# A change to a kernel

A Trainium2 kernel in raw Bass. Each change is traced through the code before it is run; then its result is given, and at the end why.

## The inputs

From the reference program:

~~~python
D_MODEL = 1024
BATCH = 1
SEQ = 1024
DEPTH = 1
D_MIX = D_MODEL
POOL_WIDTH = D_MIX // 4
POOL_WINDOWS = (2, 4, 8, 16)
N_POOL_GROUPS = len(POOL_WINDOWS)
POOL_GROUP_DIM = POOL_WIDTH // N_POOL_GROUPS
SSD_WIDTH = D_MIX - POOL_WIDTH
SSD_HEAD_DIM = 64
SSD_HEADS = SSD_WIDTH // SSD_HEAD_DIM
SSD_GROUPS = 4
SSD_HEADS_PER_GROUP = SSD_HEADS // SSD_GROUPS
SSD_STATE = 128
SSD_CONV = 4
SSD_CHUNK = 128
SSD_CONV_DIM = SSD_WIDTH + 2 * SSD_GROUPS * SSD_STATE
IN_PROJ_DIM = POOL_WIDTH + SSD_WIDTH + SSD_CONV_DIM + SSD_HEADS
N_EXPERT_GROUPS = 4
EXPERTS_PER_GROUP = 8
N_EXPERTS = N_EXPERT_GROUPS * EXPERTS_PER_GROUP
TOP_K = 2
EXPERT_FF = 512
MOE_BLOCK = 128
NORM_EPS = 1e-6
N_MIXERS = 4
HEAD_DIM = 64
N_Q_HEADS = D_MODEL // HEAD_DIM
N_KV_HEADS = 4
GQA_GROUP = N_Q_HEADS // N_KV_HEADS
ATTN_Q_DIM = N_Q_HEADS * HEAD_DIM
ATTN_KV_DIM = N_KV_HEADS * HEAD_DIM
ATTN_IN_DIM = ATTN_Q_DIM + 2 * ATTN_KV_DIM
SWA_WINDOW = 128
SWA_BLOCK = 128
MOBA_BLOCK = 256
def setup_inputs(seed=0):
    out = dict(first_inputs(seed))
    for name, value in second_inputs(seed + 1).items():
        if name != "x":
            out[name + "_2"] = value
    return out
def setup_inputs(seed=0):
    import zlib
    import numpy as np
    out = dict(_drawn_inputs(seed))
    spreads = {}
    factors = {'b_group': 6.06,
     'b_router': 4.984,
     'norm_mix_2': 5.799,
     'norm_ffn_2': 4.076,
     'swa_sinks_2': 31.464}
    for name, (base, spread) in spreads.items():
        noise = np.random.default_rng([zlib.crc32(name.encode()), seed]).standard_normal(out[name].shape)
        drawn = base * np.exp(spread * noise) if base else spread * noise
        out[name] = __import__('jax').numpy.asarray(drawn.astype(out[name].dtype))
    for name, factor in factors.items():
        out[name] = (out[name] * factor).astype(out[name].dtype)
    return out
~~~

## The kernel

This version passes the check below. Parts that the changes do not touch are left out, as marked.

~~~python
from contextlib import ExitStack, contextmanager
import concourse.bass as bass
from concourse import mybir
import numpy as np
ALU = mybir.AluOpType
ACT = mybir.ActivationFunctionType
AX = mybir.AxisListType
F32 = mybir.dt.float32
F32R = mybir.dt.float32r
I32 = mybir.dt.int32
P = 128
T = 1024
D = 1024
KT = D // P
# ... lines 15 to 17 left out
EARLY = 2
CONV = 4
HEADS, HD, GROUPS, STATE = 12, 64, 4, 128
HPG = HEADS // GROUPS
CH = 128
NCH = T // CH
EG, EPG = 4, 8
NE = EG * EPG
FF = 512
TOK = 32
CT = P // TOK
EARLY = 3
NGRP = -(-(2 * T // TOK + NE - 1) // CT)
NTAB = NGRP * CT + CT
# ... lines 32 to 37 stand in the diff
Q_HEADS, KV_HEADS = 16, 4
FFT = 2816 // P
FF_DOWN, FF_LAST = 4, 6
ORDER = (4, 5, 6, 7, 0, 1, 2, 3)
EPS = 1e-6
BIG = 3.0e38
ROUND = 1.5 * 2.0 ** 23
MOD_FIRST = 6
CREDIT = 400
FIRST = ((0, 0), (0, 1), (0, 2), (0, 3), (0, 4), (1, 0), (1, 1), (1, 2), (1, 3), (1, 4)) + tuple((h, k) for k in range(5, KT) for h in range(2))
LAG = 4
COLS = {}
_at = 0
for _n, _w in (("b_ada", 48), ("conv_w", CONV_T * CONV), ("conv_b", CONV_T), ("d_skip", SSD_T),
# ... lines 52 to 54 left out
    COLS[_n] = slice(_at, _at + _w)
    _at += _w
NCOLS = _at
CONSTS = {}
_at = 0
for _n, _w in (("ident", P), ("ones", P), ("upto", P), ("pool_first", 32), ("pool_inv", 2), ("before", P),
               ("iota8", 8), ("iota128", P), ("group_steps", NGRP), ("tokid", NT),
               ("prio", NE), ("rank_at", NE)):
    CONSTS[_n] = slice(_at, _at + _w)
    _at += _w
NCONST, NEARLY = _at, CONSTS["before"].start
class Lane:
# ... lines 67 to 70 left out
    def start(self, eng):
        self.e = eng
        eng.sem_inc(self.sem, CREDIT)
# ... lines 74 to 76 left out
    def __call__(self, ins, name=None):
# ... lines 78 to 98 left out
class Stage:
    def __init__(self, nc, name, counts, marks):
        self.nc, self.name, self.counts, self.marks = nc, name, counts, marks
        self.ctx, self.sems, self.open = ExitStack(), [], False
# ... lines 103 to 108 left out
    def __exit__(self, *a):
        self.ctx.close()
    def sb(self, name, shape, dt=F32):
        return self.ctx.enter_context(self.nc.sbuf_tensor(f"{self.name}_{name}", shape, dt))
    def ps(self, name, shape, dt=F32):
        return self.ctx.enter_context(self.nc.psum_tensor(f"{self.name}_{name}", shape, dt))
    def sem(self, name):
        self.sems.append(self.ctx.enter_context(self.nc.semaphore(f"{self.name}_{name}")))
# ... lines 117 to 124 left out
class Steps:
# ... lines 126 to 128 left out
    def start(self, e, eng):
        for n in self.owner[eng]:
            e.sem_inc(self.sem[n], self.lead)
    def done(self, ins, name):
        ins.then_inc(self.sem[name], 1)
    def skip(self, e, name):
        e.sem_inc(self.sem[name], 1)
    def wait(self, e, name, step):
        e.wait_ge(self.sem[name], step + (self.lead + 1))
class Gemm:
    def __init__(self, st, kt=KT, psum=True, given=None, name="w"):
# ... lines 140 to 148 left out
        self.s_loaded = [st.sem(f"{name}_loaded{b}") for b in range(2)]
# ... lines 150 to 153 left out
    def load(self, sp, i, base, b, src, kt=KT):
        sp.wait_ge(self.s_split, 2 * i + (base + b + 1))
        sp.dma_start(self.raw[:, b, 0:kt * P], src).then_inc(self.s_loaded[b], 16)
    def split(self, pool, i, base, b, kt=KT):
        raw, hi, lo = (x[:, b, 0:kt * P] for x in (self.raw, self.hi, self.lo))
        pool.wait_ge(self.s_loaded[b], 16 * i + 16 * (base // 2 + 1))
        pool.wait_ge(self.s_mult, 2 * i + (base + b + 1))
        pool.nop(nofuse=True)
# ... lines 162 to 164 left out
    def first(self, sp=None, by=None, srcs=()):
        for b in range(2):
            if sp:
                sp.dma_start(self.raw[:, b, :], srcs[b]).then_inc(self.s_loaded[b], 16)
            if by:
                if b == 0:
                    by.sem_inc(self.s_split, 2)
                by.wait_ge(self.s_loaded[b], 16)
                by.nop(nofuse=True)
                by.tensor_copy(self.hi[:, b, :], self.raw[:, b, :]).then_inc(self.s_first, 1)
                by.wait_ge(self.s_first, b + 1)
                by.tensor_tensor(self.lo[:, b, :], self.raw[:, b, :], self.hi[:, b, :].bitcast(F32), ALU.subtract).then_inc(self.s_split, 1)
    def after_first(self, pool):
        pool.wait_ge(self.s_split, 4)
        pool.sem_inc(self.s_hi, 2)
    def mult(self, pe, i, base, b, xh, xl, kt=KT, hs=(0, HALF), before=None, to=None):
        pe.wait_ge(self.s_split, 2 * i + (base + b + 3))
        pe.wait_ge(self.s_emptied, 2 * i + (base + b + 1))
        for h in hs:
            o = self.acc[b][:, h:h + HALF] if to is None else self.acc[b][:, to:to + HALF]
            for k in range(kt):
                if before and h == hs[0]:
                    before(k)
                for t, (w, x) in enumerate(((self.hi, xh), (self.hi, xl), (self.lo, xh))):
# ... lines 189 to 197 left out
class PerPair:
    def __init__(self, st, name, per=1):
        self.sem, self.per = st.sem("p_" + name), per
    def start(self, e):
        e.sem_inc(self.sem, 2 * self.per)
# ... lines 203 to 215 left out
class Kernel:
    def __init__(self, nc, ins, out, counts, marks):
        self.nc, self.ins, self.out, self.counts, self.marks = nc, ins, out, counts, marks
# ... lines 219 to 227 left out
    def build(self, upto=None):
        nc = self.nc
        with ExitStack() as ctx:
            sb = lambda n, s, d=F32: ctx.enter_context(nc.sbuf_tensor(n, s, d))
# ... lines 232 to 236 left out
            self.x = sb("x_res", [P, KT, T])
            x_at = nc.sbuf_base - 4 * KT * T
            self.s_xout = ctx.enter_context(nc.semaphore("x_out"))
            self.xt_dram = nc.dram_tensor("xt_scratch", (P, KT, T), F32).ap()
            self.acs_dram = nc.dram_tensor("acs_scratch", (NCH, HEADS, CH), F32).ap()
            self.h_dram = nc.dram_tensor("h_scratch", (T, D), F32).ap()
            self.xs_dram = nc.dram_tensor("xs_scratch", (KT // 2, P, T), F32).ap()
            self.blk_dram = nc.dram_tensor("blk_scratch", (8, 7, P, HALF), F32).ap()
            self.a_dram = nc.dram_tensor("a_scratch", (FF_LAST, P, T), F32).ap()
            self.y_dram = nc.dram_tensor("y_scratch", (NGRP * P, D), F32).ap()
            with nc.sbuf_tensor("xh_mix", [P, KT, T], F32R) as self.xh, nc.sbuf_tensor("xl_mix", [P, KT, T], F32R) as self.xl:
# ... lines 248 to 253 stand in the diff
                self.places = nc.alloc_sbuf_tensor_at("places", [P, NPAIR + RING, 2 * D], F32, offset=x_at)
                self.hot_r = nc.alloc_sbuf_tensor_at("hot_r", [P, FF // P * D], F32R, offset=x_at + 4 * KT * D)
                self.raw = self.places[:, NPAIR:, :]
                self.mixer_out()
            with self.weights:
                self.weights.sb("room", [P, FF // P // 2 + RING, 2 * D])
                self.wup = self.places[:, 0:KT // 2, :].rearrange("p a (b d) -> p (a b) d", b=2)
                self.wdown = self.places[:, KT // 2:NPAIR, :].rearrange("p a (b d) -> p (a b) d", b=2)
                self.xg, self.idx = self.weights.sb("xg", [P, D]), self.weights.sb("idx", [P, 1], I32)
                self.s_idx, self.s_g = self.weights.sem("idx"), self.weights.sem("gathered")
                self.gate2 = self.weights.sb("gate2", [P, YW])
# ... lines 265 to 271 stand in the diff
    def col(self, name, k=0, n=1):
        a = COLS[name].start + k
        return self.cols[:, a:a + n]
    def const(self, name, rows=P):
        at = CONSTS[name]
        if at.start >= NEARLY:
            return self.late[0:rows, at.start - NEARLY:at.stop - NEARLY]
        return self.consts[0:rows, at]
    def rstd(self, st, sq_sum, total, rstd, name="rstd", after=None):
        def pe(e):
            after(e)
# ... lines 283 to 285 left out
        def dve(e):
            st.wait(e, st.pe, name + "_sum")
            st.dve(e.tensor_scalar(rstd[:, :], total[:, :], 1.0 / D, EPS, ALU.mult, ALU.add))
# ... lines 289 to 294 left out
    def scale_split(self, st, rstd, scale, shift, tmp, rstd_name):
        lanes = {0: st.dve, 1: st.dve if shift is not None else st.pool}
        def lo(e, k):
            st.wait(e, st.act, f"hi{k}")
            hi, out, t = self.xh[:, k, :].bitcast(F32), self.xl[:, k, :], tmp[:, k % 4, :]
            if shift is None:
                ins = e.tensor_tensor(out, t, hi, ALU.subtract)
            else:
                ins = e.scalar_tensor_tensor(out, t, shift[:, k:k + 1], hi, ALU.add, ALU.subtract)
# ... lines 304 to 345 left out
    def modulation(self, st, wa, silu_c, s_wa, first, trips, per=3):
        s_ada = st.sem("ada")
        def load(e, i):
            for k in range(per):
                e.wait_ge(s_ada, per * i + (k + 1))
                e.dma_start(wa[k], self.ins["w_ada"][per * i + (first + k)]).then_inc(s_wa[k], 16)
        def dve(e, i):
            for k in range(per):
                e.wait_ge(s_wa[k], 16 * i + 16)
                e.scalar_tensor_tensor(wa[k], wa[k], 1.0, silu_c[:, :], ALU.mult, ALU.mult,
                                       accum_out=self.mod[:, bass.ds(per * i + (first + k), 1)]).then_inc(s_ada, 1)
        def finish(e):
            e.wait_ge(s_ada, per + per * trips)
            ts = slice(first, 48)
            b = self.cols[:, COLS["b_ada"].start + first:COLS["b_ada"].start + 48]
            st.dve(e.tensor_tensor(self.mod[:, ts], self.mod[:, ts], b, ALU.add))
            st.dve.settle()
            one = slice(8, 16) if first == 0 else slice(32, 40)
            st.dve(e.tensor_scalar(self.mod[:, one], self.mod[:, one], 1.0, None, ALU.add), "mod")
        return load, dve, finish, s_ada
    def mixer_in(self):
        ins, nc = self.ins, self.nc
# ... lines 368 to 371 left out
        self.xbc = self.keep.enter_context(nc.sbuf_tensor("xbc", [P, CONV_T, T], F32))
        self.dt_tok, self.acs_tok = (self.keep.enter_context(nc.sbuf_tensor(n, [P, NCH * HEADS], F32)) for n in ("dt_tok", "acs_tok"))
        x = self.x
        order = [t for k in range(KT) for t in (KT + k, k)] + [2 * KT, 2 * KT + 1, 46, 47]
        with self.stage("in") as st:
            g = Gemm(st)
            raw = st.sb("raw", [P, 2, PAD + T])
# ... lines 379 to 382 left out
            wa_own = st.sb("wa", [P, D])
# ... lines 384 to 387 left out
            silu_c, rbc, junk = wrk[:, 1, 0:D], wrk[:, 0, 0:T], self.acc_sq
# ... lines 389 to 394 left out
            halves = [slice(h * HALF, (h + 1) * HALF) for h in range(2)]
# ... lines 396 to 400 left out
            W = ins["w_in"]
# ... lines 402 to 406 left out
            with st.block() as blk:
                @blk.sync
                def _(e):
# ... lines 410 to 415 left out
                    def weights(b):
                        e.dma_start(g.raw[:, b, :], W[b]).then_inc(g.s_loaded[b], 16)
# ... lines 418 to 434 left out
                    for b in range(2):
                        g.load(e, 0, 2, b, W[2 + b])
                    st.wait(e, st.act, f"raw{NT - 1}")
                    e.dma_start(self.xt_dram, x[:, :, :]).then_inc(self.s_xout, 16)
                    e.wait_ge(self.s_xout, 16)
                    st.wait(e, st.dve, "scaled%d%d" % FIRST[-1])
                    with e.Fori(0, N_SILU) as i:
                        g.load(e, i, 4, 0, W[2 * i + 4])
                        ada_load(e, i)
                        g.load(e, i, 4, 1, W[2 * i + 5])
                    e.dma_start(wpool[:, :, :], ins["w_pool"]).then_inc(s_wp, 16)
                    for n in range(4 + 2 * N_SILU, LAST - 1):
                        g.load(e, 0, *side(n), W[n])
# ... lines 448 to 450 left out
                    g.load(e, 0, *side(LAST - 1), W[LAST - 1])
                    e.wait_ge(s_acs, 16)
                @blk.gpsimd
                def _(e):
                    st.pool.start(e)
                    g.first(by=e)
# ... lines 457 to 463 left out
                def _(e):
                    st.pe.start(e)
                    e.sem_inc(g.s_mult, 2)
# ... lines 467 to 478 left out
                    def product(b, h, k):
                        for t, (w, v) in enumerate(((g.hi, self.xh), (g.hi, self.xl), (g.lo, self.xh))):
# ... lines 481 to 503 left out
                    with e.Fori(0, N_SILU - 1) as i:
                        for b in range(2):
                            g.mult(e, i, 2, b, self.xh, self.xl)
                    for n in range(CONV_T, U + 1):
                        g.mult(e, 0, *side(n), self.xh, self.xl)
# ... lines 509 to 515 left out
                    g.mult(e, 0, *side(U + 1), self.xh, self.xl)
# ... lines 517 to 524 left out
                    for j in range(POOL_T):
                        g.mult(e, 0, *side(V + j), self.xh, self.xl)
# ... lines 527 to 535 left out
                    for n in range(V + POOL_T, LAST):
                        g.mult(e, 0, *side(n), self.xh, self.xl)
                @blk.scalar
                def _(e):
# ... lines 540 to 552 left out
                    def roots(q):
                        st.wait(e, st.dve, f"inv{q}")
                        c = slice(NB * q, NB * q + NB)
# ... lines 556 to 639 left out
                def _(e):
                    st.dve.start(e)
                    e.sem_inc(g.s_emptied, 2)
                    e.sem_inc(s_ada, 4)
                    st.dve(e.memset(raw[:, :, 0:PAD], 0.0), "zeros")
                    e.wait_ge(s_cols, 32)
                    ones = slice(KT, 2 * KT)
# ... lines 647 to 654 left out
                    def inverse(q):
                        c = slice(NB * q, NB * q + NB)
                        st.wait(e, st.act, f"sq{NB * q + NB - 1}")
                        st.dve(e.tensor_scalar(root[:, c], sums[:, c], 1.0 / D, EPS, ALU.mult, ALU.add))
# ... lines 659 to 664 left out
                    def biased(k):
                        e.wait_ge(s_first_ada, 2 * k + 2)
                        c = slice(k, KT + k + 1, KT)
# ... lines 668 to 674 left out
                    def low(n):
                        h, k = FIRST[n]
                        st.wait(e, st.act, f"hi{h}{k}")
                        st.dve(e.scalar_tensor_tensor(self.xl[:, k, halves[h]], tmp[n % 4], self.mod[:, k:k + 1],
# ... lines 679 to 761 left out
                    for j in range(POOL_T):
# ... lines 763 to 775 left out
                        for half, src in ((0, s), (1, r)):
                            rows = slice(64 * half, 64 * half + 64)
                            first = self.consts[rows, CONSTS["pool_first"].start + 16 * j:CONSTS["pool_first"].start + 16 * j + 16]
# ... lines 779 to 789 left out
    def ssd(self):
        ins, xbc, zs = self.ins, self.xbc, self.zs
        keep = lambda n, shape: self.keep.enter_context(self.nc.sbuf_tensor(n, shape, F32))
        self.member, self.member_t, self.w_first = keep("member", [P, SSD_T, 32]), keep("member_t", [P, SSD_T, P]), keep("w_first", [P, 2, D])
        self.s_member, self.s_w_first = (self.keep.enter_context(self.nc.semaphore(n)) for n in ("member_loaded", "w_first_loaded"))
        with self.stage("ssd") as st:
# ... lines 796 to 824 left out
            with st.block() as blk:
# ... lines 826 to 856 left out
                def _(e):
# ... lines 858 to 873 left out
                    def outputs(c):
# ... lines 875 to 879 left out
                        for w, x, last in ((xdt, m[b], False), (state, ce[c % 3], True)):
                            wait(e, "ce" if last else "m", c)
# ... lines 882 to 992 left out
    def mixer_out(self):
        x, acc, ins = self.x, self.acc_sq, self.ins
        xbc, zs, Q = self.xbc, self.zs, T // 4
        R = EG + NE
        with self.stage("mixout") as st:
# ... lines 998 to 1008 left out
            first = [(h, k) for k in range(KT) for h in range(2)]
            halves = [slice(h * HALF, (h + 1) * HALF) for h in range(2)]
            y = lambda h, j: xbc[:, SSD_T + j, halves[h]]
            with st.block() as blk:
                @blk.sync
                def _(e):
                    for b in range(2):
                        e.sem_inc(g.s_loaded[b], 16)
# ... lines 1017 to 1022 left out
                    for n in range(IN_MIXER):
# ... lines 1024 to 1030 left out
                        e.dma_start(self.raw[:, self.place(o, p), :], self.expert_pair(o, p)).then_inc(self.s_w[p], 16)
# ... lines 1032 to 1046 left out
                def _(e):
                    st.pe.start(e)
                    e.sem_inc(g.s_mult, 2)
# ... lines 1050 to 1104 left out
                def _(e):
# ... lines 1106 to 1112 left out
                    e.dma_start(x[:, :, :], self.xt_dram).then_inc(s_x, 16)
# ... lines 1114 to 1116 left out
                    for k in range(KT):
# ... lines 1118 to 1121 left out
                        e.dma_start(self.xt_dram[:, k, :], x[:, k, :]).then_inc(self.s_spill, 16)
                @blk.vector
                def _(e):
                    st.dve.start(e)
                    e.sem_inc(g.s_emptied, 2)
                    e.sem_inc(g.s_split, 2)
# ... lines 1128 to 1136 left out
                    def low(h, j):
                        st.wait(e, st.act, f"hi{h}{j}")
                        st.dve(e.tensor_tensor(self.xl[:, POOL_T + j, halves[h]], y(h, j), self.xh[:, POOL_T + j, halves[h]].bitcast(F32), ALU.subtract), f"lo{h}{j}")
# ... lines 1140 to 1170 left out
    def route(self):
        ins, nc, x = self.ins, self.nc, self.x
        R, NB = EG + NE, NGRP + 2
        with self.stage("route") as st:
            HBUF, HELD = 6, RING + 2
            HTOK = RING_AT - HBUF // 2
            htok = lambda t: self.raw[:, HTOK + t % HBUF // 2, t % 2 * D:(t % 2 + 1) * D]
# ... lines 1178 to 1181 left out
            turned = [st.ps(f"turned{b}", [P, D]) for b in range(2)]
# ... lines 1183 to 1188 left out
            W = {}
            def buf(name, *shape):
                n = int(np.prod(shape))
                if name not in W and n >= P and taken["at"] + n <= FF // P * D:
                    W[name] = spare[:, taken["at"]:taken["at"] + n]
                    taken["at"] += n
                elif name not in W:
                    W[name] = st.sb(name, [P, n])
                a = W[name][:, 0:n]
# ... lines 1198 to 1211 left out
            with st.block() as blk:
                @blk.sync
                def _(e):
                    e.dma_start(self.late[:, :], ins["consts"][:, NEARLY:NCONST]).then_inc(s_late, 16)
                    for n in range(IN_MIXER, RING + AHEAD):
                        o, p = n // NPAIR, n % NPAIR
                        at = self.place(o, p)
# ... lines 1219 to 1223 left out
                        if n >= RING:
                            e.wait_ge(self.s_copied[n - RING], 2)
# ... lines 1226 to 1230 left out
                    e.wait_ge(self.s_spill, 16 * KT)
                @blk.gpsimd
                def _(e):
# ... lines 1234 to 1236 left out
                    st.pool(e.tensor_copy(before_r, self.const("before")), "exact")
# ... lines 1238 to 1245 left out
                    e.indirect_dma_start(out=self.xg[:, :], out_offset=None, in_=self.h_dram,
                                         in_offset=bass.IndirectOffsetOnAxis(ap=self.idx[:, 0:1], axis=0)).then_inc(self.s_g, 16)
# ... lines 1248 to 1297 left out
                def _(e):
# ... lines 1299 to 1316 left out
                    e.wait_ge(self.s_spill, 16 * KT)
                    for p in range(NPAIR):
# ... lines 1319 to 1321 left out
                        e.activation(self.places[:, p, :], self.raw[:, self.place(0, p), :], ACT.Copy).then_inc(self.s_copied[p], 2)
                @blk.vector
                def _(e):
# ... lines 1325 to 1345 left out
                    do(e.tensor_scalar(root[:, :], small[:, 0:NT], 1.0 / D, EPS, ALU.mult, ALU.add))
# ... lines 1347 to 1410 left out
                    for k in range(2):
                        c = slice(k * NT, (k + 1) * NT)
# ... lines 1413 to 1415 left out
                    first = buf("first", NE)
                    do(e.scalar_tensor_tensor(first, start, 1.0, end, ALU.add, ALU.min))
                    do(e.tensor_scalar(first, first, 1.0, None, ALU.max))
                    do(e.tensor_copy(self.copied_at[:, :], first))
# ... lines 1420 to 1431 left out
                    do(e.tensor_scalar(turns, row, float(NPAIR) / RING, (RING_AT + 0.5) / RING - 0.5, ALU.mult, ALU.add))
                    do(e.tensor_scalar(turns, turns, ROUND, -ROUND, ALU.add, ALU.add))
                    do(e.tensor_scalar(ring, row, float(NPAIR), float(NPAIR + RING_AT), ALU.mult, ALU.add))
                    do(e.scalar_tensor_tensor(ring, turns, -float(RING), ring, ALU.mult, ALU.add))
# ... lines 1436 to 1446 left out
    def place(self, o, p):
        return (NPAIR * o + p + RING_AT) % RING
# ... lines 1449 to 1451 left out
    def experts(self):
        raw, s_w = self.raw, self.s_w
# ... lines 1454 to 1456 left out
        with self.stage("moe") as st:
            wup, wdown = self.wup, self.wdown
            xg, idx, s_idx, s_g = self.xg, self.idx, self.s_idx, self.s_g
# ... lines 1460 to 1464 left out
            xturn = st.ps("xturn", [P, D])
            s_copied = self.s_copied
            s_upfree, s_downfree = st.sem("up_free"), st.sem("down_free")
# ... lines 1468 to 1474 left out
            def landed(code, t, n):
                at = code % CODE + t // 2
                return self.places[:, bass.ds((at // (NPAIR + RING) * NPAIR + at) % (NPAIR + RING), 1), D * (t % 2):D * (t % 2 + n)].rearrange("p a d -> p (a d)")
            flat = lambda w, t, n: w[:, t:t + n, :].rearrange("p t d -> p (t d)")
            rows = lambda j: slice(TOK * j, TOK * (j + 1))
            def copy_up(e, k, v, pieces, o, then=lambda: None):
                for n_, (t, n) in enumerate(pieces):
                    e.wait_ge(s_w[t // 2], o // CODE * 16 + 16)
                    e.wait_ge(s_upfree, KT * v + (t + n))
                    e.nop(nofuse=True)
                    to, src = flat(wup, t, n), landed(o, t, n)
                    m = e.activation(to, src, ACT.Copy) if k == "act" else e.tensor_copy(to, src)
                    m.then_inc(s_copied[t // 2], n)
                    if n_ == 0:
                        then()
            def copy_down(e, k, v, o):
# ... lines 1491 to 1493 left out
                e.nop(nofuse=True)
                to, src = flat(wdown, t - KT, n), landed(o, t, n)
                m = e.activation(to, src, ACT.Copy) if k == "act" else e.tensor_copy(to, src)
                m.then_inc(s_copied[t // 2], n)
# ... lines 1498 to 1508 left out
            def copy_x_last(e, g):
                e.wait_ge(s_xt["act"], g + 1)
                e.nop(nofuse=True)
# ... lines 1512 to 1516 left out
            def send(e, g, j):
                e.nop(nofuse=True)
                e.wait_ge(s_yout, CT * g + (CT + 2))
                e.nop(nofuse=True)
                e.wait_ge(s_sent[j], 16 * g + 32)
                e.nop(nofuse=True)
# ... lines 1523 to 1525 left out
            with st.block() as blk:
                @blk.sync
                def _(e):
                    def load(x, p, was, gone, source):
                        e.wait_ge(s_copied[was], 2 * gone)
                        e.nop(nofuse=True)
                        e.wait_ge(s_w[p], 16 * x)
                        at = self.place(x, p)
                        dst = raw[:, at, :] if isinstance(at, int) else raw[:, bass.ds(at, 1), :].rearrange("p o d -> p (o d)")
                        e.dma_start(dst, self.expert_pair(source, p)).then_inc(s_w[p], 16)
                    def copied(x):
                        return e.value_load(self.copied_at[0:1, x:x + 1] if isinstance(x, int) else self.copied_at[0:1, bass.ds(x, 1)], min_val=1, max_val=NTAB)
                    source = e.value_load(self.order[0:1, EARLY:EARLY + 1], min_val=0, max_val=NE - 1)
                    load(EARLY, NPAIR - 1, 0, copied(1), source)
                    with e.Fori(1, NE - 3) as i:
                        gone = copied(i)
                        source = e.value_load(self.order[0:1, bass.ds(i + 3, 1)], min_val=0, max_val=NE - 1)
                        for p in range(NPAIR - 1):
# ... lines 1544 to 1557 stand in the diff
                def _(e):
                    def gather(g):
                        e.nop(nofuse=True)
                        e.tensor_copy(idx[:, :], self.rows[:, g:g + 1] if isinstance(g, int) else self.rows[:, bass.ds(g, 1)]).then_inc(s_idx, 1)
                        e.wait_ge(s_idx, g + 1)
                        e.nop(nofuse=True)
                        e.indirect_dma_start(out=xg[:, :], out_offset=None, in_=self.h_dram,
                                             in_offset=bass.IndirectOffsetOnAxis(ap=idx[:, 0:1], axis=0)).then_inc(s_g, 16)
                    n = ngroups(e)
                    e.wait_ge(s_g, 16)
                    e.wait_ge(s_xturn, 1)
                    gather(1)
                    e.wait_ge(s_g, 32)
                    e.wait_ge(s_xturn, 2)
                    gather(2)
                    with e.Fori(0, NGRP - 1) as i:
                        with e.If(i + 1 < n):
                            e.wait_ge(s_g, 16 * i + 48)
                            e.wait_ge(s_xturn, i + 3)
                            gather(i + 3)
                    e.wait_ge(s_g, 16 * n + 32)
                @blk.tensor
                def _(e):
                    n = ngroups(e)
                    e.sem_inc(s_upfree, KT)
                    e.sem_inc(s_downfree, FF // P)
                    def turn_x(g):
                        e.wait_ge(s_g, 16 * g + 16)
# ... lines 1586 to 1588 left out
                    def up(v, u, g):
                        if u == CT - 1:
                            e.wait_ge(s_xtlast, g + 1)
                        for t in range(KT):
                            if t % 2 == 0:
                                e.wait_ge(s_copied[t // 2], 2 * v + 2)
# ... lines 1595 to 1600 left out
                            m.then_inc(s_upfree, 1)
                    def down(v, u, order=tuple(range(FF // P))):
                        e.wait_ge(s_at, v + 2)
                        e.wait_ge(s_yout, v + 1)
                        for t in order:
                            if t % 2 == 0:
                                e.wait_ge(s_copied[(t + KT) // 2], 2 * v + 2)
# ... lines 1608 to 1611 left out
                    def group(g, unit, first=False):
                        e.wait_ge(s_xt["act"], g + 1)
                        e.wait_ge(s_xt["dve"], g + 1)
                        for u in range(CT):
                            up(unit(u), u, g)
                            if u or not first:
# ... lines 1618 to 1626 left out
                def _(e):
                    n = ngroups(e)
                    e.preload_act_table(ACT.Silu)
                    for j in range(CT):
                        e.sem_inc(s_sent[j], 32)
                    def silu(v, u):
                        e.wait_ge(s_at, v + 1)
                        e.wait_ge(s_upfree, KT * v + 2 * KT)
                        e.nop(nofuse=True)
                        e.activation(act_[:, :], hu[u % 2][:, 0:FW], ACT.Silu).then_inc(s_silu, 1)
                    def group(g, unit, first=False):
                        x = {} if first else {-1: expert(e, unit(-1))}
                        x[0] = expert(e, unit(0))
                        for u in range(CT):
                            if u or not first:
                                silu(unit(u - 1), (u - 1) % CT)
                                copy_up(e, "act", unit(u), LATE_ACT, x[u])
                                if u != 1 or not first:
# ... lines 1645 to 1653 left out
                            if not first:
# ... lines 1655 to 1667 left out
                    e.nop(nofuse=True)
                @blk.vector
                def _(e):
                    n = ngroups(e)
                    e.sem_inc(s_yout, 2)
                    e.sem_inc(s_at, 1)
# ... lines 1674 to 1676 left out
                    def turn_a(v):
                        e.wait_ge(s_act, v + 1)
                        e.wait_ge(s_downfree, FF // P * v + FF // P)
                        e.nop(nofuse=True)
                        e.transpose(at[:, :], act_[:, :]).then_inc(s_at, 1)
                    def y_out(v, u, g):
# ... lines 1683 to 1686 left out
                        e.nop(nofuse=True)
# ... lines 1688 to 1690 left out
                    def group(g, unit, first=False):
                        x = {} if first else {-1: expert(e, unit(-1))}
                        for u in range(CT):
                            if u or not first:
                                gated(unit(u - 1), (u - 1) % CT)
                                if u != 1 or not first:
# ... lines 1697 to 1700 left out
                            if u >= 2 or not first:
# ... lines 1702 to 1709 left out
                            if u == 0 and not first:
# ... lines 1711 to 1723 left out
                    y_out(CT * n + (CT - 1), CT - 1, n)
    def middle(self):
        x, ins = self.x, self.ins
        self.keep = ExitStack()
        QKV = (Q_HEADS + 2 * KV_HEADS) * HD // P
        HT = NT // 2
        self.qkv_at = self.nc.sbuf_base
        self.qkv = self.keep.enter_context(self.nc.sbuf_tensor("qkv", [P, QKV, T], F32))
        sq = self.sq_mid = self.keep.enter_context(self.nc.sbuf_tensor("sq_mid", [P, 2, KT * P], F32))
        self.dist = sq[:, 0, 0:4 * P].rearrange("p (w k) -> p w k", w=2)
        self.s_dist = self.keep.enter_context(self.nc.semaphore("dist_loaded"))
        with self.stage("mid") as st:
            g = Gemm(st, psum=False)
            g.acc = [st.ps(f"acc{b}", [P, HALF]) for b in range(2)]
            later = [st.sb(f"y{k}", [P, 2, D]) for k in range(2)]
            ys = lambda k, n: self.qkv[:, QKV - 2 * HT + 2 * n + k, :] if n < HT else later[k][:, n % 2, :]
            rows = [self.acc_sq[:, :].rearrange("p (r t) -> p r t", r=2), st.sb("rows1", [P, 2, HALF])]
            weigh = self.w_route[:, :, 0:TOK]
            squared = [sq[:, 0, :], sq[:, 1, :], rows[1][:, :, :].rearrange("p r t -> p (r t)"), self.acc_sq[:, :]]
            squared += [*squared[0:3], ys(0, NT - 1)]
            small, root, fold = st.sb("small", [P, 2, 2 * HT]), st.sb("root", [P, 2, 2 * HT]), st.sb("fold", [P, KT])
            diag = st.sb("diag", [P, HT, P])
            turned = [st.ps(f"turned{b}", [P, D]) for b in range(2)]
            sums, spread = st.ps("sums", [P, HALF]), st.ps("spread", [P, HALF])
            chunks = lambda a: a.rearrange("p (t i) -> p t i", i=TOK)
            s_g = [st.sem(f"g{n}") for n in range(NT)]
            t3 = lambda a: a.rearrange("p (k t) -> p k t", k=KT)
            tokens = lambda n: slice(n * P, (n + 1) * P)
            half = lambda h: slice(HALF * h, HALF * (h + 1))
            W = ins["w_qkv"]
# ... lines 1754 to 1760 stand in the diff
                    with e.Fori(0, QKV // 2) as i:
                        for b in range(2):
                            g.load(e, i, QKV, b, W[2 * i + b])
                    st.wait(e, st.pe, "sums1")
                    e.dma_start(self.dist, ins["dist"]).then_inc(self.s_dist, 16)
                @blk.gpsimd
                def _(e):
                    def gather(n):
                        if n >= HT + 2:
                            st.wait(e, st.pe, f"turned{n - 2}")
                        for k in range(2):
                            at = n + NT * k
                            e.indirect_dma_start(out=ys(k, n), out_offset=None, in_=self.y_dram,
                                                 in_offset=bass.IndirectOffsetOnAxis(ap=self.slots[:, at:at + 1], axis=0)).then_inc(s_g[n], 16)
# ... lines 1775 to 1788 left out
                def _(e):
                    st.pe.start(e)
                    e.sem_inc(g.s_mult, 2)
# ... lines 1792 to 1798 left out
                    def square_sums(h):
                        st.wait(e, st.dve, "weigh")
                        st.wait(e, st.act, f"sq{HT * h + HT - 1}")
                        for k in range(KT):
                            for t in range(HT):
                                m = e.matmul(sums[TOK * t:TOK * (t + 1), P * h:P * (h + 1)], weigh[:, k, :], squared[HT * h + t][:, k * P:(k + 1) * P],
                                             start=(k == 0), stop=(k == KT - 1), tile_position=(0, TOK * t))
                        st.pe(m, f"sums{h}")
                    def spread_rows(h, r):
# ... lines 1808 to 1812 left out
                        for c in range(HT):
                            o = spread[:, :].rearrange("p (t c i) -> p t c i", c=HT, i=TOK)[:, :, c, :]
                            m = e.matmul(o, self.const("ones"), chunks(diag[:, c, :]), start=True, stop=True)
                        st.pe(m, f"spread{h}{r}")
                    def product(h, j, before=None):
                        g.mult(e, j // 2, QKV * h, j % 2, self.xh, self.xl, hs=(HALF * h,), before=before, to=0)
# ... lines 1819 to 1851 left out
                def _(e):
                    st.act.start(e)
                    e.preload_act_table(ACT.Sqrt)
                    def scale(n):
                        e.wait_ge(s_g[n], 32)
                        y = ys(0, n)
                        st.act(e.activation(y, y, ACT.Copy, scale=self.gates[:, n:n + 1]), f"scaled{n}")
                    def square(n):
                        st.wait(e, st.dve, f"x{n}")
                        if n >= HT:
                            st.wait(e, st.pe, "sums0")
                        st.act(e.activation(t3(squared[n]), x[:, :, tokens(n)], ACT.Square), f"sq{n}")
                    def high(h, ks):
                        if h == 0 and 0 in ks:
                            st.wait(e, st.dve, "fold")
                            st.wait(e, st.dve, f"x{HT - 1}")
# ... lines 1868 to 1875 left out
                    for n in range(HT):
                        scale(n)
                    for n in range(HT - 1):
                        square(n)
                    high(0, range(KT))
                    square(HT - 1)
# ... lines 1882 to 1898 left out
                def _(e):
                    st.dve.start(e)
                    e.sem_inc(g.s_emptied, 2)
                    g.first(by=e)
# ... lines 1903 to 1915 left out
                    def low(h, ks):
                        for k in ks:
                            st.wait(e, st.act, f"hi{h}{k}")
                            st.dve(e.scalar_tensor_tensor(self.xl[:, k, half(h)], x[:, k, half(h)], fold[:, k:k + 1],
                                                          self.xh[:, k, half(h)].bitcast(F32), ALU.mult, ALU.subtract), f"lo{h}{k}")
                    def squares(h):
# ... lines 1922 to 1927 left out
                        one, two = small[:, h, 0:HT], small[:, h, HT:]
                        st.dve(e.tensor_scalar(one, both[:, 0, :], 1.0 / D, EPS, ALU.mult, ALU.add))
# ... lines 1930 to 1932 left out
                        st.dve(e.scalar_tensor_tensor(two, both[:, 1, :], 1.0 / D, one, ALU.mult, ALU.mult))
# ... lines 1934 to 1939 left out
                    def diagonals(h, r):
# ... lines 1941 to 1943 left out
                        for t in range(HT):
                            at = HT * r + t
# ... lines 1946 to 1958 left out
                    e.wait_ge(self.s_spill, 16 * (KT + KT // 2))
                    for n in range(HT):
                        if n < HT - 1:
# ... lines 1962 to 1964 left out
                    mix(HT)
# ... lines 1966 to 1968 left out
                    for j in range(HT):
                        if j:
                            mix(HT + j)
                        evict(0, j)
                        add(HT + j)
# ... lines 1974 to 1991 left out
    def attention(self):
# ... lines 1993 to 1995 left out
        with self.stage("att") as st:
# ... lines 1997 to 2004 left out
            front = [self.nc.alloc_sbuf_tensor_at(f"ff_{n}", [P, 2, KT * P], d, offset=self.qkv_at + 8 * KT * P * i)
# ... lines 2006 to 2014 left out
            cols = lambda n: slice(n * P, (n + 1) * P)
            keys = lambda n: slice(0 if n else P, 2 * P)
            seen = lambda n: slice(max(n - 1, 0) * P, (n + 1) * P)
            windows = lambda n: (0, 1) if n else (1,)
            heads = lambda a: a.rearrange("p (h k) -> p h k", h=G4)
            half = lambda j: slice(64 * (j % 2), 64 * (j % 2) + 64)
            pair = lambda u: slice(2 * (u % 2), 2 * (u % 2) + 2)
            rest = lambda n: slice(HALF * windows(n)[0], 2 * HALF)
            def both(u):
                return [(j, 4 * (u // 2) + j) for j in (2 * (u % 2), 2 * (u % 2) + 1)]
            with st.block() as blk:
                @blk.sync
                def _(e):
                    wait(e, "scores", NU - 1)
                    for b in range(2):
                        e.dma_start(g.raw[:, b, :], self.ins["swa_w_out"][b]).then_inc(g.s_loaded[b], 16)
                @blk.gpsimd
                def _(e):
                    start(e, "pool")
                    self.clear_sems(e)
                    for u in range(NU):
                        for j, g in both(u):
                            wait(e, "rden", g)
                            e.nop(nofuse=True)
# ... lines 2039 to 2041 left out
                def _(e):
# ... lines 2043 to 2079 left out
                    def first_product(ks):
# ... lines 2081 to 2084 left out
                        for k in ks:
                            for t, (w, x) in enumerate(((g.hi, self.xh), (g.hi, self.xl), (g.lo, self.xh))):
# ... lines 2087 to 2104 left out
                def _(e):
                    start(e, "act")
                    e.preload_act_table(ACT.Exp)
                    def exps(u, i):
                        n, (j, g) = u // 2, both(u)[i]
                        wait(e, "shift", u)
                        if i == 0:
                            e.activation(esink[:, pair(u), :], esink[:, pair(u), :], ACT.Exp)
# ... lines 2113 to 2120 left out
                    def high(u):
                        wait(e, "pv", u)
                        x = slice(G4 * (u % 2), G4 * (u % 2) + G4)
# ... lines 2124 to 2139 left out
                def _(e):
# ... lines 2141 to 2152 left out
                    def shift(u):
                        wait(e, "scored", both(u)[1][1])
                        done(e.scalar_tensor_tensor(neg[:, pair(u), :], mx[:, pair(u), :], -1.0, nsink[:, pair(u), :], ALU.mult, ALU.min), "neg")
                        wait(e, "neg", u)
                        done(e.tensor_tensor(esink[:, pair(u), :], neg[:, pair(u), :], nsink[:, pair(u), :], ALU.subtract), "shift")
# ... lines 2158 to 2167 left out
                    def low(u):
                        wait(e, "o_hi", u)
                        x = slice(G4 * (u % 2), G4 * (u % 2) + G4)
                        done(e.tensor_tensor(self.xl[:, x, cols(u // 2)], heads(op[:, u % 2 * HALF:u % 2 * HALF + HALF]),
                                             self.xh[:, x, cols(u // 2)].bitcast(F32), ALU.subtract), "o_lo")
                    def split(b):
                        e.wait_ge(g.s_loaded[b], 16)
                        e.nop(nofuse=True)
# ... lines 2176 to 2205 left out
    def tail(self):
        x, acc_sq, ins = self.x, self.acc_sq, self.ins
        xh, xl = self.xh, self.xl
        HT, K2, NPR, NDN = NT // 2, KT // 2, FFT, 2 * FF_DOWN
        A, B = slice(0, HALF), slice(HALF, T)
        with self.ff as st:
# ... lines 2212 to 2239 left out
            up, down, last, outw = ins["w_up"], ins["w_down"], ins["w_last"], ins["swa_w_out"]
# ... lines 2241 to 2259 left out
            with st.block() as blk:
                @blk.sync
                def _(e):
                    for h in range(2):
                        for s in range(2):
                            e.sem_inc(s_stored[h][s], 16)
                    for b in s_mixed:
                        e.sem_inc(s_mixed[b], 16)
# ... lines 2268 to 2375 left out
                    for b in range(2):
                        e.wait_ge(s_o[b], 16 * HT)
                @blk.gpsimd
                def _(e):
                    st.pool.start(e)
                    w_lo.start(e)
                    e.sem_inc(gd.s_split, 2)
# ... lines 2383 to 2406 left out
                def _(e):
                    st.pe.start(e)
                    prod.start(e)
                    e.sem_inc(g.s_mult, 2)
                    e.sem_inc(gd.s_mult, 2)
# ... lines 2412 to 2532 left out
                def _(e):
# ... lines 2534 to 2630 left out
                    def pair(q, s):
# ... lines 2632 to 2707 left out
                def _(e):
# ... lines 2709 to 2711 left out
                    e.sem_inc(g.s_emptied, 2)
                    e.sem_inc(gd.s_emptied, 2)
# ... lines 2714 to 2718 left out
                    e.sem_inc(g.s_split, 2)
# ... lines 2720 to 2837 left out
                    def pair(q, s, cornered=False, mix=True, between=lambda n: None):
# ... lines 2839 to 2940 left out
def layout(a):
# ... lines 2942 to 2944 left out
    first = a["w_in"][0]
# ... lines 2946 to 2983 left out
    place = [r if r < EARLY else EARLY + (8 * (r - EARLY) + 7) % (NE - EARLY) for r in range(NE)]
# ... lines 2985 to 3007 left out
        "w_qkv": tiles(wqkv),
# ... lines 3009 to 3013 left out
def program(nc, shapes, counts):
    ins = {k: nc.dram_tensor(f"in_{k}", s, F32, kind="ExternalInput").ap() for k, s in shapes.items()}
# ... lines 3016 to 3030 left out
~~~

## The check

Each version is built for the chip and then run in the instruction-level simulator with its race detector on. The run must end, and the outputs must be finite and agree with the reference within bounds. A version can fail by a data race, a semaphore race, a deadlock, NaN or inf, wrong values, a read of memory that it has not written, or a refusal by the build. The simulator fills memory that was never written with NaN and refuses most reads of bytes that still belong to an earlier tile.

## Change 1, to the kernel above

~~~diff
--- before.py
+++ after.py
@@ -32,6 +32,7 @@
 UT = KT + FF // P
 NPAIR, RING, CODE = UT // 2, 17, 32
 RING_AT = 6
+W_PLACE, X_PLACE = 13, 2
 IN_MIXER = 10
 AHEAD = 6
 FW, YW = FF // CT, D // CT
@@ -248,6 +249,7 @@
                 self.mixer_in()
                 self.ssd()
                 self.s_spill = ctx.enter_context(nc.semaphore("x_spilled"))
+                self.s_wqkv = [ctx.enter_context(nc.semaphore(f"w_qkv{b}")) for b in range(2)]
                 self.weights = self.stage("moew")
                 self.s_w = [self.weights.sem(f"w{p}") for p in range(UT // 2)]
                 self.s_copied = [self.weights.sem(f"copied{p}") for p in range(NPAIR)]
@@ -265,7 +267,8 @@
                 self.route()
                 self.experts()
             self.xh = sb("xh", [P, KT, T], F32R)
-            self.xl = sb("xl", [P, KT, T], F32R)
+            self.x = sb("x_late", [P, KT, T])
+            self.xl = nc.alloc_sbuf_tensor_at("xl", [P, KT, T], F32R, offset=x_at)
             self.middle()
             self.attention()
             self.tail()
@@ -1544,14 +1547,18 @@
                             load(i + 3, p, p + 1, gone, source)
                         load(i + 3, NPAIR - 1, 0, copied(i + 1), source)
                     n = ngroups(e)
-                    for p in (0, 2, 1, 3):
+                    def left(c):
+                        x, p = c // NPAIR, c % NPAIR
+                        gone = copied(x)
+                        e.wait_ge(s_copied[p], 2 * gone)
                         e.nop(nofuse=True)
-                        e.wait_ge(s_copied[p], 2 * CT * n + (2 * (CT + 1) - (p == KT // 2 - 1)))
-                        if p == KT // 2 - 1:
-                            e.nop(nofuse=True)
-                            e.wait_ge(s_upfree, KT * CT * n + KT * (CT + 1))
-                        pair = slice(2 * p, 2 * p + 2)
-                        e.dma_start(self.x[:, pair, :], self.xt_dram[:, pair, :]).then_inc(self.s_spill, 16)
+                    last = NE * NPAIR
+                    left(last - RING + (W_PLACE - self.place(0, last)) % RING)
+                    for b in range(2):
+                        e.dma_start(raw[:, W_PLACE, D * b:D * (b + 1)], self.ins["w_qkv"][b]).then_inc(self.s_wqkv[b], 16)
+                    for k in range(KT // 2):
+                        left(last - RING + (X_PLACE + k - self.place(0, last)) % RING)
+                        e.dma_start(raw[:, X_PLACE + k, :].rearrange("p (a t) -> p a t", a=2), self.xt_dram[:, 2 * k:2 * k + 2, :]).then_inc(self.s_spill, 16)
                     for j in range(CT // 2):
                         send(e, n, j)
                 @blk.gpsimd
@@ -1754,7 +1761,10 @@
             with st.block() as blk:
                 @blk.sync
                 def _(e):
-                    g.first(sp=e, srcs=[W[b] for b in range(2)])
+                    for b in range(2):
+                        e.wait_ge(self.s_wqkv[b], 16)
+                        e.sem_inc(g.s_loaded[b], 16)
+                    e.wait_ge(s_g[HT - 1], 32)
                     with e.Fori(0, QKV // 2 - 1) as i:
                         for b in range(2):
                             g.load(e, i, 2, b, W[2 * i + (2 + b)])
~~~

### Trace

1. The hunks in order.
- Hunk 1 adds the constants `W_PLACE = 13` and `X_PLACE = 2`.
- Hunk 2 adds two semaphores `self.s_wqkv[b]`.
- Hunk 3 rebinds `self.x` to a new tensor `x_late` [P, KT, T] and places `xl` at `x_at`, the bytes of `x_res`.
- Hunk 4, SP queue of `experts`: the waits on `s_copied` and `s_upfree` and the reload of x into `self.x` go. A helper `left(c)` comes in. `w_qkv[0..1]` is loaded into `raw[:, 13]`, and `xt_dram` into `raw[:, 2..5]`, still counted on `s_spill`.
- Hunk 5, SP queue of `middle`: `g.first(sp=e, ...)` is replaced by waits on `s_wqkv`, increments of `g.s_loaded`, and a wait on `s_g[HT - 1]`.

2. Constants. KT = 8, FF // P = 4, UT = 12, NPAIR = 6, RING = 17, RING_AT = 6, NE = 32. `places` is [P, 23, 2048] fp32: 8192 bytes per place, 188416 bytes from `x_at`. `raw = places[:, 6:]`, so ring place r begins at `x_at + 8192 * (6 + r)`. `x_res` is 32768 bytes, places 0 to 3, which is `wup`. `room` is 19 places, and 4 + 19 = 23 agrees, so `room` starts at `x_at + 32768`: `xh_mix` and `xl_mix`, which `build` allocates after `x_res`, are freed before it.

3. Which ring loads last used places 13 and 2 to 5? `last = 192`, and `self.place(0, 192) = 198 % 17 = 11`. For the weights c = 175 + (13 − 11) = 177, so x = 29, p = 3. Check: `place(29, 3) = (174 + 3 + 6) % 17 = 13`. For k = 0, (2 − 11) % 17 = 8, c = 183, x = 30, p = 3, and `place(30, 3) = 189 % 17 = 2`. k = 1 gives c = 184 (30, 4), place 3. k = 2 gives 185 (30, 5), place 4. k = 3 gives 186 (31, 0), place 5. All lie within the last 17 loads, 175 to 191, so each is the final occupant.

4. Is `2 * copied(x)` on `s_copied[p]` the right release? The ring loop's `load(i + 3, p, p + 1, gone, ...)` overwrites load c − 17 = 6(i + 3) + p − 17 = 6i + p + 1, that is expert i, pair p + 1, and waits `s_copied[p + 1] >= 2 * copied(i)`. For p = 5 the previous load is 6(i + 1) + 0, with `copied(i + 1)`. So the occupant (x, p) is released at `s_copied[p] >= 2 * copied(x)`, exactly what `left` waits for. Indices 29, 30 and 31 fit 32 entries. The write against the copy-out is ordered by `e.wait_ge(s_copied[p], 2 * gone)`.

5. Could the old DMA into that place still be landing? The copy waits `s_w[t // 2] >= o // CODE * 16 + 16` before reading, so a copied place has landed. An expert with no tokens may never be copied; how `copied_at` and `order` treat it rests partly on lines left out. This is an open minor risk of a write-write race.

6. Does `x_late` alias ring places 2 to 5? Ring place 2 starts at `x_at + 65536`, and four places end at `x_at + 98304`. After `with self.weights` closes, allocation resumes after `x_res`: `xh` at `x_at + 32768` to `+ 65536`, then `x_late` at `x_at + 65536` to `+ 98304`. The addresses match, and the layout matches too: place 2 + k holds `xt_dram[:, 2k:2k + 2, :]`, which is `x[:, 2k:2k + 2, :]`. The footprint equals the old `xl` allocation, so space does not grow.

7. Does ring place 13 alias the middle stage's `g.raw`? It starts at `x_at + 8192 * 19 = x_at + 155648`. After `x_late` come `qkv`, QKV = 24 · 64 / 128 = 12 rows of 4096 bytes = 49152, ending at `x_at + 147456`, then `sq_mid`, 8192 bytes, ending at `x_at + 155648`. `Gemm(st, psum=False)` allocates next. Its allocation lines are left out; the place coincides with its first tensor, and `raw[:, b, :]` is 4096 bytes per b, matching `D * b`.

8. Who writes those bytes under the name that is read? In `middle`, the Vector queue runs `g.first(by=e)`: `by.tensor_copy(self.hi[:, b, :], self.raw[:, b, :])`. Before the change `sp.dma_start(self.raw[:, b, :], srcs[b])` wrote the mid stage's `raw`. Now no instruction writes that tensor before this read. The bytes were written as `places`, by a DMA in `experts`, before the mid stage's tensor existed. The same holds for x: the reload targets `raw[:, X_PLACE + k]`, a view of `places`, while `middle` reads `x = self.x`, now `x_late`, in `square`, `low` and the adds that follow `e.wait_ge(self.s_spill, 16 * (KT + KT // 2))`. No printed line writes `x_late` before those reads.

9. Does the passing code already hand data across names? `wup`, `wdown` and `raw` are all views of `places`, written and read under that name. The old reload wrote `self.x` and `middle` read `self.x`; this reload by name is what reclaimed the bytes from `places`. `front` in `attention` aliases `qkv`, and its uses are left out. No printed case reads bytes under a name other than the last writer's. The simulator refuses most reads of bytes that still belong to an earlier tile, and both reads in step 8 are of that kind. The `tensor_copy` from `g.raw[:, 0, :]` is the first data read printed on the Vector queue in `middle`, reached on every schedule.

10. Semaphores. `s_wqkv[b]` gets one increment of 16 and one wait of 16. `sem_inc(g.s_loaded[b], 16)` follows that wait and replaces the DMA's 16, so `by.wait_ge(self.s_loaded[b], 16)` and the later `16 * i + 16 * (base // 2 + 1)` keep their counts. The first `g.load` waits `s_split >= 3`, reached only after the split of b = 0, so its increment cannot meet the first wait. `s_spill` gets 8 · 16 + 4 · 16 = 192 = 16 · 12, as waited.

11. The wait `s_g[3] >= 32`: with HT = 4, `gather(3)` has no PE wait because 3 < HT + 2, and its two DMAs give 32. The printed lines show no cycle through SP.

12. Removed waits. The `s_upfree` wait protected `wup` from the x reload, which no longer writes there. `xl` now takes those bytes and is first written in `middle`'s `low`, after the `moe` stage. The stage boundary code is left out. `xl` is written under its own name before `mult` reads it.

13. Weighing. Addresses, ring indices and semaphore counts agree. The fault met on every schedule is the read of the mid stage's `raw`, and then `x_late`, whose bytes were last written as `places`. The race of step 5 is only possible. The forecast is a refused read of memory that still belongs to another tile.

Verdict before the run: it reads memory that it has not written, or goes out of bounds (chance of passing: 38 in 100).

### Result

The version read memory that it had not written, or went out of bounds.

~~~text
RuntimeError: Attempt to read data for sbuf tensor mid_w_raw (id: 112) accessed memory that's potentially conflicting with
  - places_2705 (line 256, 
~~~

## Why change 1 failed

Another version passed the same check. Against the failing version:

~~~diff
--- before.py
+++ after.py
@@ -254,6 +254,9 @@
                 self.s_w = [self.weights.sem(f"w{p}") for p in range(UT // 2)]
                 self.s_copied = [self.weights.sem(f"copied{p}") for p in range(NPAIR)]
                 self.places = nc.alloc_sbuf_tensor_at("places", [P, NPAIR + RING, 2 * D], F32, offset=x_at)
+                at_place = lambda p: x_at + 8 * D * (NPAIR + p)
+                self.x_late = nc.alloc_sbuf_tensor_at("x_late", [P, KT, T], F32, offset=at_place(X_PLACE))
+                self.w_early = nc.alloc_sbuf_tensor_at("w_early", [P, 2, KT * P], F32, offset=at_place(W_PLACE))
                 self.hot_r = nc.alloc_sbuf_tensor_at("hot_r", [P, FF // P * D], F32R, offset=x_at + 4 * KT * D)
                 self.raw = self.places[:, NPAIR:, :]
                 self.mixer_out()
@@ -267,7 +270,8 @@
                 self.route()
                 self.experts()
             self.xh = sb("xh", [P, KT, T], F32R)
-            self.x = sb("x_late", [P, KT, T])
+            sb("x_room", [P, KT, T])
+            self.x = self.x_late
             self.xl = nc.alloc_sbuf_tensor_at("xl", [P, KT, T], F32R, offset=x_at)
             self.middle()
             self.attention()
@@ -1555,10 +1559,10 @@
                     last = NE * NPAIR
                     left(last - RING + (W_PLACE - self.place(0, last)) % RING)
                     for b in range(2):
-                        e.dma_start(raw[:, W_PLACE, D * b:D * (b + 1)], self.ins["w_qkv"][b]).then_inc(self.s_wqkv[b], 16)
+                        e.dma_start(self.w_early[:, b, :], self.ins["w_qkv"][b]).then_inc(self.s_wqkv[b], 16)
                     for k in range(KT // 2):
                         left(last - RING + (X_PLACE + k - self.place(0, last)) % RING)
-                        e.dma_start(raw[:, X_PLACE + k, :].rearrange("p (a t) -> p a t", a=2), self.xt_dram[:, 2 * k:2 * k + 2, :]).then_inc(self.s_spill, 16)
+                        e.dma_start(self.x_late[:, 2 * k:2 * k + 2, :], self.xt_dram[:, 2 * k:2 * k + 2, :]).then_inc(self.s_spill, 16)
                     for j in range(CT // 2):
                         send(e, n, j)
                 @blk.gpsimd
@@ -1742,6 +1746,7 @@
         with self.stage("mid") as st:
             g = Gemm(st, psum=False)
             g.acc = [st.ps(f"acc{b}", [P, HALF]) for b in range(2)]
+            g.raw = self.w_early
             later = [st.sb(f"y{k}", [P, 2, D]) for k in range(2)]
             ys = lambda k, n: self.qkv[:, QKV - 2 * HT + 2 * n + k, :] if n < HT else later[k][:, n % 2, :]
             rows = [self.acc_sq[:, :].rearrange("p (r t) -> p r t", r=2), st.sb("rows1", [P, 2, HALF])]
~~~

The message is the check's rule at work: a read of `mid_w_raw` was refused because its bytes may still belong to `places`. In `experts`, `e.dma_start(raw[:, W_PLACE, D * b:D * (b + 1)], self.ins["w_qkv"][b])` writes through a view of `places`, at `x_at + 8 * 1024 * (6 + 13) = x_at + 155648`. In `middle` the change removed `g.first(sp=e, ...)`, whose DMA was what wrote `mid_w_raw` under its own name in the passing kernel. `g.first(by=e)` then runs `by.tensor_copy(self.hi[:, b, :], self.raw[:, b, :])`, the first read of `mid_w_raw` that the printed lines make, on a tensor no instruction has yet written and whose bytes overlap `places`.

The repair allocates `w_early` at `at_place(W_PLACE)`, loads into it and sets `g.raw = self.w_early`, so writer and reader share one name. It treats x alike: `x_late` at `at_place(X_PLACE)`, loaded by name, with `x_room` holding the allocator's position. That second read was never reached in the failing run. With the repair the reader no longer depends on where the allocator puts `mid_w_raw`; that no other tensor in use takes those bytes still rests on the order of allocation.

On a chip the load lands at the same address in both versions. If `mid_w_raw` begins exactly there, as the printed sizes sum to, only the checker objects; the `Gemm` allocation lines are left out, the message confirms overlap only, and this is not run.

The trace in hindsight. The forecast was right, by the right cause. Steps 8 and 9 decided it: the mid stage's `raw` is read by `g.first(by=e)` with its bytes last written as `places`, the pair the message names. Step 7 rested on left-out `Gemm` allocation lines; the message confirms overlap with `places`, not the exact start. Steps 5 and 12 rested on left-out lines; the passing version keeps `left` and still leaves out the `s_upfree` wait, so neither doubt showed in the simulator. The second fault named, the `x_late` read, is absent from the passing version, which loads it by name.

To carry over. When a load is moved into an earlier stage and aimed at aliased SBUF bytes, check that the later reader uses the same tensor name the DMA wrote. Matching address sums alone do not satisfy the simulator and rest on allocation order.
